# Transformer layer with two feed-forwards, attention and long-convolution mixing

A Trainium2 kernel in raw Bass, and a series of changes to it. Each change is traced through the code, then its result is given.

The kernel keeps the residual transposed in SBUF and takes it through a gated feed-forward, a mixing stage of four attention heads with a long convolution, a second feed-forward and a final norm. Weight tiles are numbered 0 to 167. The sync engine loads each into one of four `raw` slots, the scalar engine copies it to a high part, the vector engine subtracts to get the low part, and the tensor engine forms three products per block. The semaphores `w_hi_made`, `w_split` and `w_used` count tiles, and `raw_landed` counts 16 per tile in each slot, so each engine waits for a tile number. Many SBUF buffers share bytes, and their order in time is kept by these counts and by further semaphores for each stage.

## The inputs

The reference program's inputs, by name, type and shape:

~~~text
x: float32 [1, 512, 1024]
rel_bias: float32 [32, 4]
ffn1_norm: float32 [1, 1024]
ffn1_w_gate: float32 [1, 1024, 2816]
ffn1_w_up: float32 [1, 1024, 2816]
ffn1_w_down: float32 [1, 2816, 1024]
mix_norm: float32 [1, 1024]
w_in: float32 [1, 1024, 3072]
lambda_q1: float32 [1, 64]
lambda_k1: float32 [1, 64]
lambda_q2: float32 [1, 64]
lambda_k2: float32 [1, 64]
diff_subln: float32 [1, 128]
hy_conv_w: float32 [1, 3, 1536]
hy_conv_b: float32 [1, 1536]
hy_f_w1: float32 [1, 33, 64]
hy_f_b1: float32 [1, 64]
hy_f_w2: float32 [1, 64, 64]
hy_f_b2: float32 [1, 64]
hy_f_w3: float32 [1, 64, 64]
hy_f_b3: float32 [1, 64]
hy_f_w4: float32 [1, 64, 1024]
hy_f_freq: float32 [1, 64]
hy_bias: float32 [1, 512]
hy_out_norm: float32 [1, 512]
w_out: float32 [1, 1024, 1024]
ffn2_norm: float32 [1, 1024]
ffn2_w_gate: float32 [1, 1024, 2816]
ffn2_w_up: float32 [1, 1024, 2816]
ffn2_w_down: float32 [1, 2816, 1024]
final_norm: float32 [1024]
~~~

## The kernel

This version passes the check below. Parts that the changes do not touch are left out, as marked.

~~~python
from contextlib import ExitStack
import math
import numpy as np
import concourse.bass as bass
from concourse import mybir
F32 = mybir.dt.float32
F32R = mybir.dt.float32r
ALU = mybir.AluOpType
ACT = mybir.ActivationFunctionType
AX = mybir.AxisListType
P = 128
D = 1024
S = 512
FF = 2816
KD = D // P
NF = FF // P
NT = S // P
HEADS = 4
DK = 64
NG = 4
D_ATT = 512
D_HY = 512
EMB = 33
FO = 64
BUCKETS = 32
EPS = 1e-6
LAMBDA_INIT = 0.8 - 0.6 * math.exp(0.0)
CHUNKS = [(0, 8), (8, 8), (16, 6)]
SLAB = 53128
RAW = 4
SPLIT = 2
N_FF1 = 0
N_DOWN1 = N_FF1 + 2 * NF
N_MIX = N_DOWN1 + 3 * KD
N_OUT = N_MIX + 6 * HEADS
N_FF2 = N_OUT + KD
N_DOWN2 = N_FF2 + 2 * NF
N_END = N_DOWN2 + 3 * KD
assert all(n % RAW == 0 for n in (N_DOWN1, N_MIX, N_OUT, N_FF2, N_DOWN2, N_END))
MIX_BANK = (4, 5, 4, 3, 5, 4, 5, 4)
X_BANKS = (3, 4, 5, 6)
OUT_TILES = [(0, 0), (0, 1), (0, 2), (1, 0), (1, 1), (1, 2), (0, 3), (1, 3)]
OUT_DONE = [OUT_TILES.index((1, pair)) for pair in range(4)]
OUT_BANKS = [(3, 6), (2, 7), (0, 1), (4, 5)]
FQ = S // 2
FORWARD_BANKS = [(0, 1, 4, 5), (6, 7, 3, 2)]
LONG_BANKS = (0, 1, 4, 5)
COLS = {}
_at = 0
for _name, _n in (("ffn1_norm", KD), ("mix_norm", KD), ("ffn2_norm", KD), ("final_norm", KD),
                  ("conv_w", 36), ("conv_b", 12), ("hy_bias", NG), ("hy_out_norm", NG),
                  ("subln", 1)):
    COLS[_name] = _at
    _at += _n
NCOLS = _at
TWO_PI_PARTS = (6.28125, round((2 * math.pi - 6.28125) * 2**21) / 2**21)
TWO_PI_PARTS += (2 * math.pi - sum(TWO_PI_PARTS),)
ROUND = 12582912.0
def build(nc, a, out):
    ctx = ExitStack()
    with ctx:
        def sem(name):
            return ctx.enter_context(nc.semaphore(name))
        slab = ctx.enter_context(nc.sbuf_tensor("slab", [P, SLAB], F32))
        base = (nc.sbuf_base - SLAB * 4 + 31) // 32 * 32
        top = [base]
        def place(name, shape, dt=F32, at=None):
            size = 4 * int(np.prod(shape[1:]))
            if at is None:
                at = top[0]
                top[0] += (size + 31) // 32 * 32
            t = nc.alloc_sbuf_tensor_at(name, shape, dt, offset=at)
            return t, at
        resid, _ = place("resid", [P, KD, S])
        x_hi, x_hi_at = place("x_hi", [P, KD, S], F32R)
        x_lo, x_lo_at = place("x_lo", [P, KD, S], F32R)
        raw, _ = place("raw", [P, RAW, 8, P])
        w_hi, _ = place("w_hi", [P, SPLIT, 8, P], F32R)
        w_lo, _ = place("w_lo", [P, SPLIT, 8, P], F32R)
        ident, _ = place("ident", [P, P])
        ones, _ = place("ones", [P, P])
        halves, _ = place("halves", [P, P])
        cols, _ = place("cols", [P, NCOLS])
        eps, _ = place("eps", [P, 1])
        rinv, _ = place("rinv", [P, S])
        ssq, _ = place("ssq", [P, S])
        lam_in, _ = place("lam_in", [P, 4, DK])
        lam, _ = place("lam", [P, 8])
        mix_r, _ = place("mix_r", [P, 48])
        soft, _ = place("soft", [P, 8])
        mlp_c, _ = place("mlp_c", [FO, 4])
        k_hi, _ = place("k_hi", [P, S], F32R)
        cos_t, _ = place("cos_t", [P, NT, FQ])
        sin_t, _ = place("sin_t", [P, NT, FQ])
        cos_i, _ = place("cos_i", [P, 2, S])
        sin_i, _ = place("sin_i", [P, 2, S])
        act3, _ = place("act3", [FO, S])
        silu, silu_at = place("silu", [P, 2, S])
        mlp_u, tmp2_at = place("mlp_u", [FO, S])
        mlp_k, _ = place("mlp_k", [FO, S])
        _, vec_at = place("vec_room", [P, 2, S])
        hid_at = top[0]
        h_hi, _ = place("h_hi", [P, NF, S], F32R)
        h_lo, _ = place("h_lo", [P, NF, S], F32R)
        assert top[0] <= base + SLAB * 4, top[0] - base - SLAB * 4
        end = top[0]
        top[0] = hid_at
        hsum, hsum_at = place("hsum", [P, NT, S])
        hdiff, _ = place("hdiff", [P, NT, S])
        bias_w = S + 3 * P
        bias, bias_at = place("bias", [P, 2, bias_w])
        q_t, q_t_at = place("q_t", [P, S])
        k_t, k_t_at = place("k_t", [P, S])
        v_t, _ = place("v_t", [P, S])
# ... lines 115 to 127 left out
        logit, _ = place("logit", [P, 2, S], at=silu_at)
        prob, _ = place("prob", [P, 2, S], at=tmp2_at)
        conv, _ = place("conv", [P, 2, S], at=vec_at)
        vec, _ = place("vec", [HEADS, 2 * S], at=vec_at)
        decay, _ = place("decay", [P, NT, S], at=attn_at)
        decay_b, _ = place("decay_b", [P, S], at=attn_t_at)
        w4, _ = place("w4", [FO, 2 * D_HY], at=att_o_at)
        spec_p, _ = place("spec_p", [P, NT, S], at=attn_at)
        spec_q, _ = place("spec_q", [P, NT, S], at=attn_t_at)
        prod, _ = place("prod", [P, 8, S], at=hsum_at)
        sig, _ = place("sig", [P, 4, S], at=x_lo_at)
        even, _ = place("even", [P, 4, S], at=x_hi_at)
        row0, _ = place("row0", [1, 2, S], at=silu_at)
        hy_o, _ = place("hy_o", [P, NG, S], at=hsum_at + 4 * NT * S)
        kern_p, _ = place("kern_p", [P, NT, S], at=x_hi_at + 4 * 4 * S)
        kern_q, _ = place("kern_q", [P, NT, S], at=x_lo_at + 4 * 4 * S)
        x_nat, _ = place("x_nat", [P, NT, D], at=hid_at)
        late_at = hid_at + 4 * (2 * NF - 7) * S
        z_t, _ = place("z_t", [EMB, S], at=late_at)
        w1, _ = place("w1", [EMB, FO], at=late_at + 4 * S)
        w2, _ = place("w2", [FO, FO], at=late_at + 4 * (S + FO))
        act_a, _ = place("act_a", [FO, 2, S], at=late_at + 4 * 2 * S)
        w3, _ = place("w3", [FO, FO], at=late_at + 4 * 4 * S)
        rel, _ = place("rel", [BUCKETS, HEADS], at=late_at + 4 * (4 * S + FO))
        onehot, _ = place("onehot", [BUCKETS, 2 * S], at=late_at + 4 * 5 * S)
        ma_hi, _ = place("ma_hi", [P, HEADS, S], F32R, at=q_t_at)
        ma_lo, _ = place("ma_lo", [P, HEADS, S], F32R, at=tmp2_at)
        mh_hi, _ = place("mh_hi", [P, NG, S], F32R, at=attn_at)
        mh_lo, _ = place("mh_lo", [P, NG, S], F32R, at=attn_t_at)
        squares, _ = place("squares", [P, HEADS, S], at=x_hi_at)
# ... lines 158 to 161 left out
        bank = [ctx.enter_context(nc.psum_tensor(f"bank{i}", [P, S], F32)) for i in range(8)]
        vec_dram = nc.dram_tensor("vec_dram", [HEADS, 2 * S], F32, kind="Internal").ap()
# ... lines 164 to 194 left out
        mix_wide = sem("mix_wide")
        mix_sq, mix_col_sum, mix_root, mix_inv, mix_spread, mix_scaled, mix_hi_made, mix_split = (
            sem(n) for n in ("mix_sq", "mix_col_sum", "mix_root", "mix_inv", "mix_spread", "mix_scaled",
                             "mix_hi_made", "mix_split"))
        fin_set, fin_turned, col_sum, col_root, rcol_set, out_even, out_odd = (
            sem(n) for n in ("fin_set", "fin_turned", "col_sum", "col_root", "rcol_set", "out_even", "out_odd"))
        dve_chain = sem("dve_chain")
        def wait(eng, s, count):
            if not (isinstance(count, int) and count <= 0):
                eng.wait_ge(s, count)
        def number(n0, stride=0, i=0):
            return n0 + i * stride if stride else n0
        def col(name, k=0):
            return cols[:, COLS[name] + k:COLS[name] + k + 1]
        def back_to_front(ap):
            return bass.AP(ap.tensor, ap.offset + P - 1, [ap.ap[0], [P, NT], [-1, P]])
        GAIN = ["ffn1_norm", "mix_norm", "ffn2_norm", "final_norm"]
        N_STAGE = [0, N_DOWN1, N_OUT, N_DOWN2]
        PER_BLOCK = [0, 3, 1, 3]
        block = ctx.enter_context(nc.Block())
        @block.sync
        def _(sp):
            def load(src, kb, n0, stride=0, i=0):
                slot = n0 % RAW
                wait(sp, w_split, number(n0 - RAW + 1, stride, i))
                dst = raw[:, slot, 0:kb, :]
                if src.shape[1] != kb:
                    dst = dst.rearrange("p (k j) c -> p k (j c)", j=2)
                sp.dma_start(dst, src).then_inc(raw_landed[slot], 16)
            def others():
                sp.dma_start(z_t[:], a["c_z"]).then_inc(mlp_landed, 16)
                sp.dma_start(w1[:], a["hy_f_w1"][0]).then_inc(mlp_landed, 16)
                with nc.allow_non_contiguous_dma(reason="columns of constants"):
                    for k, name in enumerate(("hy_f_b1", "hy_f_b2", "hy_f_b3", "hy_f_freq")):
                        sp.dma_start(mlp_c[:, k:k + 1], a[name].rearrange("o f -> f o")).then_inc(mlp_landed, 16)
                    sp.dma_start(w2[:], a["hy_f_w2"][0]).then_inc(mlp_landed, 16)
                    sp.dma_start(w3[:], a["hy_f_w3"][0]).then_inc(mlp_landed, 16)
                    for name, key in (("mix_norm", "mix_norm"), ("ffn2_norm", "ffn2_norm"),
                                      ("conv_b", "hy_conv_b"), ("hy_bias", "hy_bias"), ("hy_out_norm", "hy_out_norm"),
                                      ("subln", "diff_subln")):
                        src = a[key].rearrange("o (k p) -> p (o k)", p=P)
                        sp.dma_start(cols[:, COLS[name]:COLS[name] + src.shape[1]], src).then_inc(cols_landed, 16)
                    sp.dma_start(cols[:, COLS["final_norm"]:COLS["final_norm"] + KD],
                                  a["final_norm"].rearrange("(k p) -> p k", p=P)).then_inc(cols_landed, 16)
                    for t in range(3):
                        sp.dma_start(cols[:, COLS["conv_w"] + 12 * t:COLS["conv_w"] + 12 * (t + 1)],
                                      a["hy_conv_w"][0, t].rearrange("(k p) -> p k", p=P)).then_inc(cols_landed, 16)
                for k, name in enumerate(("lambda_q1", "lambda_k1", "lambda_q2", "lambda_k2")):
                    sp.dma_start(lam_in[:, k, :], a[name].to_broadcast([P, DK])).then_inc(lam_landed, 16)
                sp.dma_start(rel[:], a["rel_bias"]).then_inc(late_landed, 16)
                sp.dma_start(onehot[:], a["c_onehot"]).then_inc(late_landed, 16)
                sp.dma_start(cos_t[:], a["c_cos"].rearrange("(t p) f -> p t f", p=P)).then_inc(dft_landed, 16)
                sp.dma_start(sin_t[:], a["c_sin"].rearrange("(t p) f -> p t f", p=P)).then_inc(dft_landed, 16)
                sp.dma_start(cos_i[:], a["c_cos_i"].rearrange("(t p) f -> p t f", p=P)).then_inc(dft_landed, 16)
                sp.dma_start(sin_i[:], a["c_sin_i"].rearrange("(t p) f -> p t f", p=P)).then_inc(dft_landed, 16)
            def gate_up(wg, wu, n_first):
                g = wg.rearrange("(k p) f -> p k f", p=P)
                u = wu.rearrange("(k p) f -> p k f", p=P)
                def body(i):
                    for b in range(2):
                        load(g[:, :, bass.ds((i * 2 + b) * P, P)], KD, n_first + 2 * b, 4, i)
                        load(u[:, :, bass.ds((i * 2 + b) * P, P)], KD, n_first + 2 * b + 1, 4, i)
                body(0)
                if n_first == N_FF1:
                    others()
                with sp.Fori(1, NF // 2) as i:
                    body(i)
            def down(wd, n_first):
                w = wd.rearrange("(k p) d -> p k d", p=P)
                with sp.Fori(0, 2) as i:
                    for j in range(4):
                        for c, (k0, kb) in enumerate(CHUNKS):
                            load(w[:, k0:k0 + kb, bass.ds((i * 4 + j) * P, P)], kb, n_first + 3 * j + c, 12, i)
            x = a["x"][0].rearrange("(t p) d -> p t d", p=P)
            for k in range(4):
                sp.dma_start(x_nat[:, :, 2 * k * P:2 * (k + 1) * P], x[:, :, 2 * k * P:2 * (k + 1) * P]).then_inc(x_landed[k], 16)
            gate_up(a["ffn1_w_gate"][0], a["ffn1_w_up"][0], N_FF1)
            down(a["ffn1_w_down"][0], N_DOWN1)
            w = a["w_in"][0].rearrange("(k p) f -> p k f", p=P)
            for h in range(HEADS):
                for m in range(6):
                    load(w[:, :, m * D_ATT + h * P:m * D_ATT + (h + 1) * P], KD, N_MIX + 6 * h + m)
            w = a["w_out"][0].rearrange("(k p) f -> p k f", p=P)
            for n, (part, pair) in enumerate(OUT_TILES):
                load(w[:, 4 * part:4 * part + 4, 2 * pair * P:2 * (pair + 1) * P], KD, N_OUT + n)
            gate_up(a["ffn2_w_gate"][0], a["ffn2_w_up"][0], N_FF2)
            down(a["ffn2_w_down"][0], N_DOWN2)
            o = out[0].rearrange("(t p) d -> p t d", p=P)
            for t in range(NT):
                for half, scaled in enumerate((out_even, out_odd)):
                    sp.wait_ge(scaled, t + 1)
                    at = slice(4 * half * P, 4 * (half + 1) * P)
                    sp.dma_start(o[:, t, at], o_nat[:, t, at]).then_inc(stored, 16)
            sp.wait_ge(stored, 16 * 2 * NT)
        @block.gpsimd
        def _(pool):
# ... lines 291 to 297 left out
            def squares(s):
                wait(pool, ssq_summed, s)
                nc.gpsimd.memset(ssq[:], 0.0).then_inc(ssq_added, 1)
                with pool.Fori(0, KD // 2) as i:
                    for b in range(2):
                        pool.wait_ge(resid_sq, number(KD * s + b + 1, 2, i))
                        pool.wait_ge(ssq_added, number((KD + 1) * s + b + 1, 2, i))
                        nc.gpsimd.tensor_tensor(ssq[:], ssq[:], sq[:, b, :], ALU.add).then_inc(ssq_added, 1)
            squares(0)
# ... lines 307 to 309 left out
            pool.wait_ge(vec_stored, 16)
            pool.wait_ge(w_used, N_MIX)
            nc.gpsimd.memset(zpad[:], 0.0).then_inc(pads_set, 1)
            for h in range(HEADS):
# ... lines 314 to 316 left out
            def own(ins):
                chain[0] += 1
                ins.then_inc(pool_chain, 1)
                pool.wait_ge(pool_chain, chain[0])
            chain = [0]
            combine = nc.gpsimd.tensor_tensor
            for f in range(2):
# ... lines 324 to 333 left out
                if f == 0:
                    pool.wait_ge(prod_set, 2)
                    combine(row0[:, 1, :], prod[0:1, 1, :], prod[0:1, 3, :], ALU.subtract).then_inc(prod_read, 1)
                combine(spec_q[:, 2 * f, :], near, far, ALU.subtract)
                ins = combine(spec_q[:, 2 * f + 1, :], near, far, ALU.add)
# ... lines 339 to 344 left out
            squares(2)
            squares(3)
        @block.scalar
        def _(act):
            act.dma_start(ident[:], a["c_ident"]).then_inc(ident_landed, 16)
            with nc.allow_non_contiguous_dma(reason="columns of constants"):
                act.dma_start(cols[:, COLS["ffn1_norm"]:COLS["ffn1_norm"] + KD],
                              a["ffn1_norm"].rearrange("o (k p) -> p (o k)", p=P)).then_inc(gain_landed, 16)
            def split(kb, n0, stride=0, i=0):
                slot, half = n0 % RAW, n0 % SPLIT
                act.wait_ge(raw_landed[slot], number(16 * (n0 // RAW + 1), 16 * stride // RAW, i))
                wait(act, w_used, number(n0 - SPLIT + 1, stride, i))
                nc.scalar.copy(w_hi[:, half, 0:kb, :], raw[:, slot, 0:kb, :]).then_inc(w_hi_made, 1)
            def resid_block(s, j, stride=0, i=0):
                at = number(j, stride, i)
                act.wait_ge(resid_set, number(KD * s + j + 1, stride, i))
                wait(act, ssq_added, number((KD + 1) * s + j, stride, i))
                nc.scalar.activation(sq[:, j % 2, :], resid[:, at, :], ACT.Square).then_inc(resid_sq, 1)
                if s < 3:
                    nc.scalar.activation(x_hi[:, at, :], resid[:, at, :], ACT.Copy,
                                         scale=cols[:, bass.ds(at + COLS[GAIN[s]], 1)]).then_inc(x_hi_made, 1)
            def root(s):
                act.wait_ge(ssq_summed, s + 1)
                nc.scalar.activation(rinv[:], bank[7][:], ACT.Sqrt, bias=eps[:], scale=1.0 / D).then_inc(root_made, 1)
            def mlp_sin(k):
                act.wait_ge(mlp_arg, k + 1)
                nc.scalar.activation(act3[:] if k == 2 else act_a[:, k, :], mlp_u[:], ACT.Sin).then_inc(mlp_act, 1)
            def gate_up(ffn, n_first, i, first=False, other=None):
                for b in range(2):
                    f0 = NF * ffn + b
# ... lines 375 to 380 left out
                    if early:
                        root(2 * ffn)
                        split(8, n + 2, 4, i)
                    act.wait_ge(gate_scaled, number(f0 + 1, 2, i))
                    wait(act, h_made, number(f0 - 1, 2, i))
                    nc.scalar.activation(silu[:, b, :], bank[b][:], ACT.Silu).then_inc(gate_act, 1)
                    split(8, n + (3 if early else 2), 4, i)
                    act.wait_ge(h_made, number(f0 + 1, 2, i))
                    nc.scalar.copy(h_hi[:, number(b, 2, i), :], bank[2 + b][:]).then_inc(h_hi_made, 1)
            def down(s, i, last=False):
                for j in range(4):
                    for c in range(3):
                        if not (last and j == 3 and c == 2):
                            split(CHUNKS[(c + 1) % 3][1], N_STAGE[s] + 3 * j + c + 1, 12, i)
                    resid_block(s, j, 4, i)
# ... lines 396 to 406 left out
            with act.Fori(0, 2) as i:
                down(1, i)
            act.wait_ge(w_used, N_MIX)
            act.dma_start(decay[:], a["c_decay"].rearrange("(t p) c -> p t c", p=P)).then_inc(filt_landed, 16)
            act.dma_start(decay_b[:], a["c_decay0"]).then_inc(filt_landed, 16)
            act.dma_start(w4[:], a["hy_f_w4"][0]).then_inc(filt_landed, 16)
            def exps(h, qb):
                for c in range(2):
                    n = 2 * (NT * h + qb) + c
                    act.wait_ge(max_set, n + 1)
                    wait(act, attn_set, NT * h + qb)
                    nc.scalar.activation(prob[:, c, :], logit[:, c, :], ACT.Exp, bias=soft[:, c:c + 1],
                                         scale=-1.0, accum_out=soft[:, 2 + c:3 + c]).then_inc(prob_set, 1)
            def tap(h, m):
                act.wait_ge(proj_read, 6 * h + 3 + m + 1)
                if m:
                    wait(act, vx_set, h)
                dst = x0c[:, h, :] if m == 0 else conv[:, m - 1, :]
                nc.scalar.activation(dst, zpad[:, m, 1:S + 1], ACT.Identity, bias=col("conv_b", 4 * m + h),
                                     scale=col("conv_w", 12 + 4 * m + h)).then_inc(tap_set, 1)
            def turned_values(h):
                act.wait_ge(vx_turned, h + 1)
                nc.scalar.copy(vx_nat[:, :, h * P:(h + 1) * P],
                               bank[7][:].rearrange("p (t c) -> p t c", t=NT)).then_inc(vx_nat_set, 1)
            def attended(h):
                for kt in range(NT):
                    act.wait_ge(attn_turned, NT * h + kt + 1)
                    nc.scalar.copy(attn_t[:, kt, :], bank[4 + kt % 2][:]).then_inc(attn_t_set, 1)
                act.wait_ge(pv_sum, h + 1)
                nc.scalar.copy(att_o[:, h, :].rearrange("p (t q) -> p t q", t=NT), back_to_front(bank[6][:])).then_inc(att_o_set, 1)
            for h in range(HEADS):
                n = N_MIX + 6 * h
# ... lines 439 to 451 left out
                for m, (hi, src) in enumerate(((q_hi, q_t), (k_hi, k_t))):
                    act.wait_ge(proj_read, 6 * h + m + 1)
                    nc.scalar.copy(hi[:], src[:]).then_inc(qk_hi_made, 1)
                act.wait_ge(v_turned, h + 1)
                nc.scalar.copy(v_nat[:], bank[7][:].rearrange("p (t c) -> p t c", t=NT)).then_inc(v_set, 1)
                split(8, n + 4)
                exps(h, 0)
# ... lines 459 to 464 left out
            def mix_square(k):
                act.wait_ge(att_o_set if k < 4 else hy_o_set, k % 4 + 1)
                src, dst = (att_o, squares) if k < 4 else (hy_o, squares_h)
                nc.scalar.activation(dst[:, k % 4, :], src[:, k % 4, :], ACT.Square).then_inc(mix_sq, 1)
            def mix_rms(part):
                act.wait_ge(mix_col_sum, (3, 4, 8)[part])
                at, n = ((0, 12), (12, 4), (16, 32))[part]
                src = bank[4][:, 0:n] if part == 2 else bank[7][:, at:at + n]
                nc.scalar.activation(mix_r[:, at:at + n], src, ACT.Sqrt, bias=eps[:],
                                     scale=1.0 / (64 if part == 2 else P)).then_inc(mix_root, 1)
            def mix_widen(g):
                act.wait_ge(mix_inv, 3)
                few = mix_r[:, 16 + 8 * g:24 + 8 * g]
                nc.scalar.copy(squares_h[:, g, :].rearrange("p (c w) -> p c w", w=64),
                               bass.AP(few.tensor, few.offset, [few.ap[0], [1, 8], [0, 64]])).then_inc(mix_wide, 1)
            def mix_hi(k):
                act.wait_ge(mix_scaled, k + 1)
                dst, gain = (ma_hi[:, k, :], col("subln")) if k < 4 else (mh_hi[:, k - 4, :], col("hy_out_norm", k - 4))
                src = att_o[:, k, :] if k < 4 else hy_o[:, k - 4, :]
                nc.scalar.activation(dst, src, ACT.Copy, scale=gain).then_inc(mix_hi_made, 1)
            exps(3, 3)
            tap(3, 2)
            def kernel_even(k):
                act.wait_ge(kern_sum, k + 1)
                nc.scalar.copy(sig[:, k, :], bank[2 * (k % 2)][:]).then_inc(kern_even, 1)
            def forward_even(f):
                for k in range(2):
                    act.wait_ge(dft_sum, 4 * f + 2 * k + 1)
                    nc.scalar.copy(even[:, 2 * f + k, :], bank[FORWARD_BANKS[f][2 * k]][:]).then_inc(spec_even, 1)
            split(8, N_OUT + 1)
            kernel_even(0)
# ... lines 496 to 530 left out
            down(3, 0)
            down(3, 1, last=True)
            act.wait_ge(col_sum, NT)
            nc.scalar.activation(rcol[:, 0:NT], bank[7][:, 0:NT], ACT.Sqrt, bias=eps[:], scale=1.0 / D).then_inc(col_root, 1)
            act.wait_ge(rcol_set, 1)
            for t in range(NT):
                act.wait_ge(fin_turned, 2 * t + 1)
                nc.scalar.activation(o_nat[:, t, 0:4 * P], bank[2 * t][:], ACT.Copy, scale=rcol[:, 4 + t:5 + t]).then_inc(out_even, 1)
        @block.vector
        def _(dve):
            links = [0]
            def link(ins):
                links[0] += 1
                ins.then_inc(dve_chain, 1)
                dve.wait_ge(dve_chain, links[0])
            def split(kb, n0, stride=0, i=0):
                slot, half = n0 % RAW, n0 % SPLIT
                dve.wait_ge(w_hi_made, number(n0 + 1, stride, i))
                nc.vector.tensor_tensor(w_lo[:, half, 0:kb, :], raw[:, slot, 0:kb, :],
                                        w_hi[:, half, 0:kb, :].bitcast(F32), ALU.subtract).then_inc(w_split, 1)
            def resid_add(s, j, stride=0, i=0):
                at = number(j, stride, i)
                per = PER_BLOCK[s]
                if s == 2:
                    dve.wait_ge(w_used, N_OUT + OUT_DONE[j // 2] + 1)
                    acc = bank[OUT_BANKS[j // 2][j % 2]][:]
                else:
                    dve.wait_ge(w_used, number(N_STAGE[s] + per * (j + 1), per * stride, i))
                    acc = bank[4 + j % 2][:]
                if s == 2:
                    ins = nc.vector.tensor_tensor(resid[:, at, :], resid[:, at, :], acc, ALU.add)
                else:
                    ins = nc.vector.scalar_tensor_tensor(resid[:, at, :], acc, 0.5, resid[:, at, :], ALU.mult, ALU.add)
                ins.then_inc(resid_set, 1)
            def resid_split(s, j, stride=0, i=0):
                at = number(j, stride, i)
                dve.wait_ge(x_hi_made, number(KD * s + j + 1, stride, i))
                nc.vector.scalar_tensor_tensor(x_lo[:, at, :], resid[:, at, :], cols[:, bass.ds(at + COLS[GAIN[s]], 1)],
                                               x_hi[:, at, :].bitcast(F32), ALU.mult, ALU.subtract).then_inc(x_split, 1)
            def invert(s):
                dve.wait_ge(root_made, s + 1)
                nc.vector.reciprocal(rinv[:], rinv[:]).then_inc(rinv_made, 1)
                dve.wait_ge(rinv_made, s + 1)
            def mlp_argument(k):
                def turn(part):
                    link(nc.vector.scalar_tensor_tensor(mlp_u[:], mlp_k[:], -part, mlp_u[:], ALU.mult, ALU.add))
                def argument():
                    if k == 0:
                        dve.wait_ge(mlp_landed, 16 * 8)
                    dve.wait_ge(mlp_sum, k + 1)
                    link(nc.vector.tensor_scalar(mlp_u[:], bank[6][0:FO, :], mlp_c[:, k:k + 1], mlp_c[:, 3:4], ALU.add, ALU.mult))
                    link(nc.vector.tensor_scalar(mlp_k[:], mlp_u[:], 0.5 / math.pi, ROUND, ALU.mult, ALU.add))
                def turns():
                    link(nc.vector.tensor_scalar(mlp_k[:], mlp_k[:], ROUND, None, ALU.subtract))
                    turn(TWO_PI_PARTS[0])
                def rest():
                    turn(TWO_PI_PARTS[1])
                    turn(TWO_PI_PARTS[2])
                def clamp():
                    nc.vector.tensor_scalar(mlp_u[:], mlp_u[:], 3.1415925, -3.1415925, ALU.min, ALU.max).then_inc(mlp_arg, 1)
                return argument, turns, rest, clamp
            def gate_up(ffn, n_first, i, first=False, other=()):
                other = list(other) + [lambda: None] * 4
                for b in range(2):
# ... lines 595 to 599 left out
                    if early:
                        split(8, n + 2, 4, i)
                        invert(2 * ffn)
                    dve.wait_ge(w_used, number(n + 1, 4, i))
                    nc.vector.tensor_tensor(bank[b][:], bank[b][:], rinv[:], ALU.mult).then_inc(gate_scaled, 1)
                    if not early:
                        split(8, n + 2, 4, i)
                    other[2 * b]()
                    dve.wait_ge(w_used, number(n + 2, 4, i))
                    nc.vector.tensor_tensor(bank[2 + b][:], bank[2 + b][:], rinv[:], ALU.mult).then_inc(up_scaled, 1)
                    if early:
                        split(8, n + 3, 4, i)
                    dve.wait_ge(gate_act, number(f0 + 1, 2, i))
                    dve.wait_ge(up_scaled, number(f0 + 1, 2, i))
                    nc.vector.tensor_tensor(bank[2 + b][:], bank[2 + b][:], silu[:, b, :], ALU.mult).then_inc(h_made, 1)
                    dve.wait_ge(h_hi_made, number(f0 + 1, 2, i))
                    at = number(b, 2, i)
                    nc.vector.tensor_tensor(h_lo[:, at, :], bank[2 + b][:], h_hi[:, at, :].bitcast(F32),
                                            ALU.subtract).then_inc(h_split, 1)
                    other[2 * b + 1]()
            def down(s, i, last=False):
                for j in range(4):
                    for c in range(3):
# ... lines 623 to 627 left out
                    else:
                        at = number(j, 4, i)
                        dve.wait_ge(resid_set, number(KD * s + j + 1, 4, i))
                        nc.vector.tensor_scalar(x_fin[:, at, :], resid[:, at, :],
                                                cols[:, bass.ds(at + COLS["final_norm"], 1)], None, ALU.mult).then_inc(fin_set, 1)
            dve.wait_ge(gain_landed, 16)
            for j in range(KD + 1):
                if j == 3:
                    split(8, 0)
                if j < KD:
                    dve.wait_ge(x_turned, j + 1)
                    nc.vector.tensor_copy(resid[:, j, :], bank[X_BANKS[j % 4]][:]).then_inc(resid_set, 1)
                if j:
                    dve.wait_ge(resid_set, j)
# ... lines 642 to 656 left out
            def minus_lambda():
                dve.wait_ge(lam_exp, 1)
                link(nc.vector.tensor_tensor(lam[:, 4:5], lam[:, 3:4], lam[:, 2:3], ALU.subtract))
                link(nc.vector.tensor_scalar(lam[:, 5:6], lam[:, 4:5], LAMBDA_INIT, None, ALU.subtract))
            def project(h, m, dst):
                n = 6 * h + m
                dve.wait_ge(w_used, N_MIX + n + 1)
                src, r = bank[n % 2][:], rinv[:]
                if m == 0:
                    src, r = (x.rearrange("p (t q) -> p t q", t=NT) for x in (src, r))
                    dst = back_to_front(dst)
                nc.vector.tensor_tensor(dst, src, r, ALU.mult).then_inc(proj_read, 1)
            def split_qk(h, m):
                dve.wait_ge(qk_hi_made, 2 * h + m + 1)
                lo, src, hi = ((q_lo, q_t, q_hi), (k_lo, k_t, k_hi))[m]
                nc.vector.tensor_tensor(lo[:], src[:], hi[:].bitcast(F32), ALU.subtract).then_inc(qk_split, 1)
            def filters(t):
                dve.wait_ge(filt_sum, 2 * t + 2)
                f, b = bank[4 + 2 * (t % 2)][:], bank[5 + 2 * (t % 2)][:]
                back = prob[:, 0, :]
                wait(dve, filt_set, 2 * t)
                nc.vector.tensor_tensor(hdiff[:, t, :], f, decay[:, t, :], ALU.mult).then_inc(filt_read, 1)
                nc.vector.tensor_tensor(back, b, decay_b[:] if t == 0 else decay[:, t, :], ALU.mult).then_inc(filt_read, 1)
                dve.wait_ge(filt_read, 2 * t + 2)
                nc.vector.tensor_tensor(hsum[:, t, :], hdiff[:, t, :], back, ALU.add).then_inc(filt_set, 1)
                nc.vector.tensor_tensor(hdiff[:, t, :], hdiff[:, t, :], back, ALU.subtract).then_inc(filt_set, 1)
            def logits(h, qb):
                if qb == 0:
                    dve.wait_ge(bias_landed[h % 2], 16 * (h // 2 + 1))
                for c in range(2):
# ... lines 687 to 690 left out
                    nc.vector.scalar_tensor_tensor(logit[:, c, :], bank[2 + c][:], -(DK ** -0.5), near,
                                                   ALU.mult, ALU.subtract).then_inc(logit_set, 1)
                for c in range(2):
                    n = 2 * (NT * h + qb) + c
# ... lines 695 to 705 left out
            def taps(h, m):
                dst = x0c[:, h, :] if m == 0 else conv[:, m - 1, :]
                dve.wait_ge(tap_set, 3 * h + m + 1)
                link(nc.vector.scalar_tensor_tensor(dst, zpad[:, m, 0:S], col("conv_w", 4 * m + h), dst, ALU.mult, ALU.add))
                link(nc.vector.scalar_tensor_tensor(dst, zpad[:, m, 2:S + 2], col("conv_w", 24 + 4 * m + h), dst, ALU.mult, ALU.add))
            def values(h):
                taps(h, 2)
                nc.vector.tensor_tensor(vx[:, h, :], conv[:, 0, :], conv[:, 1, :], ALU.mult).then_inc(vx_set, 1)
# ... lines 714 to 754 left out
            def mix_invert(part):
                at, n = ((0, 12), (12, 4), (16, 32))[part]
                dve.wait_ge(mix_root, part + 1)
                nc.vector.reciprocal(mix_r[:, at:at + n], mix_r[:, at:at + n]).then_inc(mix_inv, 1)
            def mix_scale(k):
                dve.wait_ge(mix_spread, k + 1)
                dst = att_o[:, k, :] if k < 4 else hy_o[:, k - 4, :]
                nc.vector.scalar_tensor_tensor(dst, dst, (1.0 - LAMBDA_INIT) if k < 4 else 1.0, bank[MIX_BANK[k]][:],
                                               ALU.mult, ALU.mult).then_inc(mix_scaled, 1)
            def mix_lo(k):
                dve.wait_ge(mix_hi_made, k + 1)
                src, hi, lo, gain = ((att_o[:, k, :], ma_hi[:, k, :], ma_lo[:, k, :], col("subln")) if k < 4 else
                                     (hy_o[:, k - 4, :], mh_hi[:, k - 4, :], mh_lo[:, k - 4, :], col("hy_out_norm", k - 4)))
                nc.vector.scalar_tensor_tensor(lo, src, gain, hi.bitcast(F32), ALU.mult, ALU.subtract).then_inc(mix_split, 1)
            def long_out(g):
                dve.wait_ge(long_sum, g + 1)
# ... lines 771 to 808 left out
            def mult(dst, x, y):
                return nc.vector.tensor_tensor(dst, x, y, ALU.mult)
            for f in range(2):
# ... lines 812 to 849 left out
                nc.vector.tensor_tensor(spec_p[:, 2 * f, :], near_a, far_a, ALU.add)
                nc.vector.tensor_tensor(spec_p[:, 2 * f + 1, :], near_a, far_a, ALU.subtract).then_inc(spec_set, 1)
                dve.wait_ge(spec_set, f + 1)
            for g in range(NG):
# ... lines 854 to 874 left out
            with dve.Fori(1, NF // 2) as i:
                gate_up(1, N_FF2, i)
            down(3, 0)
            down(3, 1, last=True)
            dve.wait_ge(col_root, 1)
            nc.vector.reciprocal(rcol[:, 4:8], rcol[:, 0:4]).then_inc(rcol_set, 1)
            dve.wait_ge(rcol_set, 1)
            for t in range(NT):
                dve.wait_ge(fin_turned, 2 * t + 2)
                nc.vector.tensor_scalar(o_nat[:, t, 4 * P:], bank[2 * t + 1][:], rcol[:, 4 + t:5 + t], None, ALU.mult).then_inc(out_odd, 1)
        @block.tensor
        def _(pe):
            def tile(dst, operand, n0, stride=0, i=0, first=True, last=True, ready=None):
                half = n0 % SPLIT
                pe.wait_ge(w_split, number(n0 + 1, stride, i))
                kb = len(operand)
                for k, (hi, lo) in enumerate(operand):
                    if ready:
                        pe.wait_ge(ready[0], ready[1] + k + 1)
                    nc.tensor.matmul(dst, w_hi[:, half, k, :], hi, start=first and k == 0, stop=False)
                    nc.tensor.matmul(dst, w_hi[:, half, k, :], lo, start=False, stop=False)
                    ins = nc.tensor.matmul(dst, w_lo[:, half, k, :], hi, start=False, stop=last and k == kb - 1)
                ins.then_inc(w_used, 1)
            x_ops = [(x_hi[:, k, :], x_lo[:, k, :]) for k in range(KD)]
            h_ops = [(h_hi[:, k, :], h_lo[:, k, :]) for k in range(NF)]
            def sum_squares(s):
                pe.wait_ge(ssq_added, (KD + 1) * (s + 1))
                nc.tensor.matmul(bank[7][:], ones[:], ssq[:], start=True, stop=True).then_inc(ssq_summed, 1)
            def gate_up(ffn, n_first, i, first=False, other=None):
                for b in range(2):
                    f0 = NF * ffn + b
                    n = n_first + 2 * b
                    wait(pe, h_split, number(f0 - 1, 2, i))
                    tile(bank[b][:], x_ops, n, 4, i, ready=(x_split, 16 * ffn) if first and b == 0 else None)
                    if first and b == 0:
                        sum_squares(2 * ffn)
                    tile(bank[2 + b][:], x_ops, n + 1, 4, i)
                    if other and b == 0:
                        other()
            def down(s, i, first=False):
                for j in range(4):
                    pe.wait_ge(resid_set, number(KD * s + j - 1, 4, i))
                    for c, (k0, kb) in enumerate(CHUNKS):
                        tile(bank[4 + j % 2][:], h_ops[k0:k0 + kb], N_STAGE[s] + 3 * j + c, 12, i,
                             first=c == 0, last=c == 2,
                             ready=(h_split, NF * (s // 2) + k0) if first and j == 0 else None)
            def mlp(k):
                src = (z_t[:], act_a[:, 0, :], act_a[:, 1, :])[k]
                if k == 0:
                    pe.wait_ge(mlp_landed, 16 * 8)
                wait(pe, mlp_act, k)
                nc.tensor.matmul(bank[6][0:FO, :], (w1, w2, w3)[k][:], src, start=True, stop=True).then_inc(mlp_sum, 1)
# ... lines 927 to 946 left out
            def project(h, m):
                n = 6 * h + m
                wait(pe, proj_read, n - 1)
                tile(bank[n % 2][:], x_ops, N_MIX + n, ready=(x_split, KD) if n == 0 else None)
            def scores(h, qb):
                for c in range(2):
                    wait(pe, logit_set, 2 * (NT * h + qb) + c - 1)
                    part, block = slice(DK * c, DK * (c + 1)), slice(qb * P, (qb + 1) * P)
                    nc.tensor.matmul(bank[2 + c][:], q_hi[part, block], k_hi[part, :], start=True, stop=False)
                    nc.tensor.matmul(bank[2 + c][:], q_hi[part, block], k_lo[part, :], start=False, stop=False)
                    nc.tensor.matmul(bank[2 + c][:], q_lo[part, block], k_hi[part, :], start=False,
                                     stop=True).then_inc(score_sum, 1)
            def of_parity(t):
                at = t // 2 + 2 * P * (t % 2)
                return slice(at, at + 2 * P - 1, 2)
            def turn_values(h):
                pe.wait_ge(vx_set, h + 1)
                pe.wait_ge(v_set, min(h + 1, HEADS))
                for t in range(NT):
                    ins = nc.tensor.transpose(bank[7][:, t * P:(t + 1) * P], vx[:, h, of_parity(t)], ident[:])
                ins.then_inc(vx_turned, 1)
            def attend(h):
                pe.wait_ge(attn_set, NT * (h + 1))
                def turn(kt):
                    wait(pe, attn_t_set, NT * h + kt - 1)
                    for qb in range(NT):
                        ins = nc.tensor.transpose(bank[4 + kt % 2][:, qb * P:(qb + 1) * P],
                                                  attn[:, qb, kt * P:(kt + 1) * P], ident[:])
                    ins.then_inc(attn_turned, 1)
# ... lines 976 to 1109 left out
            def out_half(n, jj):
# ... lines 1111 to 1121 left out
                if jj:
                    ins.then_inc(w_used, 1)
            pe.wait_ge(w_split, N_OUT + 1)
            pe.wait_ge(spec_even, 4)
            out_half(0, 0)
            out_half(0, 1)
            def out_1():
                pe.wait_ge(w_split, N_OUT + 2)
                pe.wait_ge(spec_read, 2)
                out_half(1, 0)
                out_half(1, 1)
            inverse(0, between=out_1)
            inverse(1)
            pe.wait_ge(w_split, N_OUT + 3)
            pe.wait_ge(hy_o_set, 1)
            out_half(2, 0)
# ... lines 1138 to 1144 left out
            for n in range(3, KD):
                pe.wait_ge(w_split, N_OUT + n + 1)
                if n == 6:
                    pe.wait_ge(mix_scaled, 8)
# ... lines 1149 to 1157 left out
            for t in range(NT):
                for half in range(2):
# ... lines 1160 to 1165 left out
                    for j in range(4):
                        pe.wait_ge(fin_set, 4 * half + j + 1)
                        ins = nc.tensor.transpose(bank[2 * t + half][:, j * P:(j + 1) * P],
                                                  x_fin[:, 4 * half + j, t * P:(t + 1) * P], ident[:])
# ... lines 1170 to 1203 left out
_INS = ["x", "rel_bias", "ffn1_norm", "ffn1_w_gate", "ffn1_w_up", "ffn1_w_down", "mix_norm", "w_in",
# ... lines 1205 to 1207 left out
def kernel(**inputs):
# ... lines 1209 to 1213 left out
    for name in _INS + list(tables):
        x = np.ascontiguousarray(inputs[name] if name in inputs else tables[name])
        arrays[f"in_{name}"] = x
        aps[name] = nc.dram_tensor(f"in_{name}", x.shape, mybir.dt.from_np(x.dtype), kind="ExternalInput").ap()
    out = nc.dram_tensor("out_0", (1, S, D), F32, kind="ExternalOutput").ap()
# ... lines 1219 to 1222 left out
~~~

## The check

Each version is built for the chip and then run in the instruction-level simulator with its race detector on. The run must end, and the outputs must be finite and agree with the reference within bounds. A version can fail by a data race (a PSUM bank conflict among them), a semaphore race, a deadlock, NaN or inf, wrong values, a read of memory that it has not written, or a refusal by the build. The simulator fills memory that was never written with NaN and refuses most reads of bytes that still belong to an earlier tile.

## Change 1, to the kernel above

~~~diff
--- before.py
+++ after.py
@@ -90,15 +90,17 @@
         soft, _ = place("soft", [P, 8])
         mlp_c, _ = place("mlp_c", [FO, 4])
         k_hi, _ = place("k_hi", [P, S], F32R)
-        cos_t, _ = place("cos_t", [P, NT, FQ])
-        sin_t, _ = place("sin_t", [P, NT, FQ])
-        cos_i, _ = place("cos_i", [P, 2, S])
-        sin_i, _ = place("sin_i", [P, 2, S])
         act3, _ = place("act3", [FO, S])
         silu, silu_at = place("silu", [P, 2, S])
         mlp_u, tmp2_at = place("mlp_u", [FO, S])
         mlp_k, _ = place("mlp_k", [FO, S])
         _, vec_at = place("vec_room", [P, 2, S])
+        cos_t, tables_at = place("cos_t", [P, NT, FQ])
+        sin_t, _ = place("sin_t", [P, NT, FQ])
+        cos_i, _ = place("cos_i", [P, 2, S])
+        sin_i, _ = place("sin_i", [P, 2, S])
+        down_lo, _ = place("down_lo", [P, SPLIT, 8, P], F32R, at=tables_at)
+        down_hi, _ = place("down_hi", [P, SPLIT, 8, P], F32R, at=tables_at + 4 * SPLIT * 8 * P)
         hid_at = top[0]
         h_hi, _ = place("h_hi", [P, NF, S], F32R)
         h_lo, _ = place("h_lo", [P, NF, S], F32R)
@@ -204,6 +206,9 @@
                 eng.wait_ge(s, count)
         def number(n0, stride=0, i=0):
             return n0 + i * stride if stride else n0
+        def ring(n):
+            n = n if n < N_FF2 else n - N_FF2
+            return (down_hi, down_lo) if N_DOWN1 < n <= N_MIX and n != N_END - N_FF2 else (w_hi, w_lo)
         def col(name, k=0):
             return cols[:, COLS[name] + k:COLS[name] + k + 1]
         def back_to_front(ap):
@@ -243,6 +248,8 @@
                     sp.dma_start(lam_in[:, k, :], a[name].to_broadcast([P, DK])).then_inc(lam_landed, 16)
                 sp.dma_start(rel[:], a["rel_bias"]).then_inc(late_landed, 16)
                 sp.dma_start(onehot[:], a["c_onehot"]).then_inc(late_landed, 16)
+            def dft_tables():
+                sp.wait_ge(w_used, N_MIX + 1)
                 sp.dma_start(cos_t[:], a["c_cos"].rearrange("(t p) f -> p t f", p=P)).then_inc(dft_landed, 16)
                 sp.dma_start(sin_t[:], a["c_sin"].rearrange("(t p) f -> p t f", p=P)).then_inc(dft_landed, 16)
                 sp.dma_start(cos_i[:], a["c_cos_i"].rearrange("(t p) f -> p t f", p=P)).then_inc(dft_landed, 16)
@@ -274,6 +281,8 @@
             for h in range(HEADS):
                 for m in range(6):
                     load(w[:, :, m * D_ATT + h * P:m * D_ATT + (h + 1) * P], KD, N_MIX + 6 * h + m)
+                if h == 0:
+                    dft_tables()
             w = a["w_out"][0].rearrange("(k p) f -> p k f", p=P)
             for n, (part, pair) in enumerate(OUT_TILES):
                 load(w[:, 4 * part:4 * part + 4, 2 * pair * P:2 * (pair + 1) * P], KD, N_OUT + n)
@@ -354,7 +363,7 @@
                 slot, half = n0 % RAW, n0 % SPLIT
                 act.wait_ge(raw_landed[slot], number(16 * (n0 // RAW + 1), 16 * stride // RAW, i))
                 wait(act, w_used, number(n0 - SPLIT + 1, stride, i))
-                nc.scalar.copy(w_hi[:, half, 0:kb, :], raw[:, slot, 0:kb, :]).then_inc(w_hi_made, 1)
+                nc.scalar.copy(ring(n0)[0][:, half, 0:kb, :], raw[:, slot, 0:kb, :]).then_inc(w_hi_made, 1)
             def resid_block(s, j, stride=0, i=0):
                 at = number(j, stride, i)
                 act.wait_ge(resid_set, number(KD * s + j + 1, stride, i))
@@ -546,8 +555,9 @@
             def split(kb, n0, stride=0, i=0):
                 slot, half = n0 % RAW, n0 % SPLIT
                 dve.wait_ge(w_hi_made, number(n0 + 1, stride, i))
-                nc.vector.tensor_tensor(w_lo[:, half, 0:kb, :], raw[:, slot, 0:kb, :],
-                                        w_hi[:, half, 0:kb, :].bitcast(F32), ALU.subtract).then_inc(w_split, 1)
+                hi, lo = ring(n0)
+                nc.vector.tensor_tensor(lo[:, half, 0:kb, :], raw[:, slot, 0:kb, :],
+                                        hi[:, half, 0:kb, :].bitcast(F32), ALU.subtract).then_inc(w_split, 1)
             def resid_add(s, j, stride=0, i=0):
                 at = number(j, stride, i)
                 per = PER_BLOCK[s]
@@ -888,12 +898,13 @@
                 half = n0 % SPLIT
                 pe.wait_ge(w_split, number(n0 + 1, stride, i))
                 kb = len(operand)
+                hi_w, lo_w = ring(number(n0, stride, i) if isinstance(i, int) else n0)
                 for k, (hi, lo) in enumerate(operand):
                     if ready:
                         pe.wait_ge(ready[0], ready[1] + k + 1)
-                    nc.tensor.matmul(dst, w_hi[:, half, k, :], hi, start=first and k == 0, stop=False)
-                    nc.tensor.matmul(dst, w_hi[:, half, k, :], lo, start=False, stop=False)
-                    ins = nc.tensor.matmul(dst, w_lo[:, half, k, :], hi, start=False, stop=last and k == kb - 1)
+                    nc.tensor.matmul(dst, hi_w[:, half, k, :], hi, start=first and k == 0, stop=False)
+                    nc.tensor.matmul(dst, hi_w[:, half, k, :], lo, start=False, stop=False)
+                    ins = nc.tensor.matmul(dst, lo_w[:, half, k, :], hi, start=False, stop=last and k == kb - 1)
                 ins.then_inc(w_used, 1)
             x_ops = [(x_hi[:, k, :], x_lo[:, k, :]) for k in range(KD)]
             h_ops = [(h_hi[:, k, :], h_lo[:, k, :]) for k in range(NF)]
~~~

The change moves the DFT tables behind `vec_room`, lays `down_hi` and `down_lo` over them, lets `ring` choose the weight buffers by tile number, and loads the tables during the mix projections. Two things are to be checked: whether `split` and `tile` resolve `ring` to the same buffers for every tile up to and including `N_MIX`, and whether `dft_tables` writes only after the last read of `down_hi` and `down_lo`.

The constants give `N_DOWN1` = 44, `N_MIX` = 68, `N_FF2` = 100 and `N_END` = 168, so `N_END - N_FF2` is 68, the first mix tile itself. The scalar engine splits tile 68 inside `with act.Fori(0, 2) as i:`, on the second trip with j = 3 and c = 2. Its `n0` is 44 + 9 + 2 + 1 = 56, and `ring(n0)` leaves the trip out, so the halves go to `down_hi` and `down_lo`. `project(0, 0)` calls `tile` with `N_MIX + n` = 68. There `n != N_END - N_FF2` is false, and `ring(68)` returns `(w_hi, w_lo)`. Half 0 of that pair still holds tile 44, a block of `ffn1_w_down`, and tile 70 replaces it only after `w_used` reaches 69. The read is ordered and the memory is written, but the matrix is the wrong one.

`dft_tables` waits for `w_used` 69, which follows tile 67, the last tile that the first feed-forward reads from the down pair, and both parts of tile 68's split, so the table loads are in order. Head 0's queries are built from feed-forward weights, and its attention carries the error to the output.

Verdict: it gives wrong values.

Result: the version gave wrong values.

~~~text
output 0 (1, 512, 1024): relative error 2.730e-01 (under 2e-2 is asked for); farthest at (0, 437, 72): 4.96538782119751 for 0.98207688331604
~~~

## Change 2, to the kernel above

~~~diff
--- before.py
+++ after.py
@@ -90,15 +90,17 @@
         soft, _ = place("soft", [P, 8])
         mlp_c, _ = place("mlp_c", [FO, 4])
         k_hi, _ = place("k_hi", [P, S], F32R)
-        cos_t, _ = place("cos_t", [P, NT, FQ])
-        sin_t, _ = place("sin_t", [P, NT, FQ])
-        cos_i, _ = place("cos_i", [P, 2, S])
-        sin_i, _ = place("sin_i", [P, 2, S])
         act3, _ = place("act3", [FO, S])
         silu, silu_at = place("silu", [P, 2, S])
         mlp_u, tmp2_at = place("mlp_u", [FO, S])
         mlp_k, _ = place("mlp_k", [FO, S])
         _, vec_at = place("vec_room", [P, 2, S])
+        cos_t, tables_at = place("cos_t", [P, NT, FQ])
+        sin_t, _ = place("sin_t", [P, NT, FQ])
+        cos_i, _ = place("cos_i", [P, 2, S])
+        sin_i, _ = place("sin_i", [P, 2, S])
+        down_lo, _ = place("down_lo", [P, SPLIT, 8, P], F32R, at=tables_at)
+        down_hi, _ = place("down_hi", [P, SPLIT, 8, P], F32R, at=tables_at + 4 * SPLIT * 8 * P)
         hid_at = top[0]
         h_hi, _ = place("h_hi", [P, NF, S], F32R)
         h_lo, _ = place("h_lo", [P, NF, S], F32R)
@@ -204,6 +206,9 @@
                 eng.wait_ge(s, count)
         def number(n0, stride=0, i=0):
             return n0 + i * stride if stride else n0
+        def ring(n):
+            n = n if n < N_FF2 else n - N_FF2
+            return (down_hi, down_lo) if N_DOWN1 < n <= N_MIX else (w_hi, w_lo)
         def col(name, k=0):
             return cols[:, COLS[name] + k:COLS[name] + k + 1]
         def back_to_front(ap):
@@ -243,6 +248,8 @@
                     sp.dma_start(lam_in[:, k, :], a[name].to_broadcast([P, DK])).then_inc(lam_landed, 16)
                 sp.dma_start(rel[:], a["rel_bias"]).then_inc(late_landed, 16)
                 sp.dma_start(onehot[:], a["c_onehot"]).then_inc(late_landed, 16)
+            def dft_tables():
+                sp.wait_ge(w_used, N_MIX + 1)
                 sp.dma_start(cos_t[:], a["c_cos"].rearrange("(t p) f -> p t f", p=P)).then_inc(dft_landed, 16)
                 sp.dma_start(sin_t[:], a["c_sin"].rearrange("(t p) f -> p t f", p=P)).then_inc(dft_landed, 16)
                 sp.dma_start(cos_i[:], a["c_cos_i"].rearrange("(t p) f -> p t f", p=P)).then_inc(dft_landed, 16)
@@ -274,6 +281,8 @@
             for h in range(HEADS):
                 for m in range(6):
                     load(w[:, :, m * D_ATT + h * P:m * D_ATT + (h + 1) * P], KD, N_MIX + 6 * h + m)
+                if h == 0:
+                    dft_tables()
             w = a["w_out"][0].rearrange("(k p) f -> p k f", p=P)
             for n, (part, pair) in enumerate(OUT_TILES):
                 load(w[:, 4 * part:4 * part + 4, 2 * pair * P:2 * (pair + 1) * P], KD, N_OUT + n)
@@ -354,7 +363,7 @@
                 slot, half = n0 % RAW, n0 % SPLIT
                 act.wait_ge(raw_landed[slot], number(16 * (n0 // RAW + 1), 16 * stride // RAW, i))
                 wait(act, w_used, number(n0 - SPLIT + 1, stride, i))
-                nc.scalar.copy(w_hi[:, half, 0:kb, :], raw[:, slot, 0:kb, :]).then_inc(w_hi_made, 1)
+                nc.scalar.copy(ring(n0)[0][:, half, 0:kb, :], raw[:, slot, 0:kb, :]).then_inc(w_hi_made, 1)
             def resid_block(s, j, stride=0, i=0):
                 at = number(j, stride, i)
                 act.wait_ge(resid_set, number(KD * s + j + 1, stride, i))
@@ -546,8 +555,9 @@
             def split(kb, n0, stride=0, i=0):
                 slot, half = n0 % RAW, n0 % SPLIT
                 dve.wait_ge(w_hi_made, number(n0 + 1, stride, i))
-                nc.vector.tensor_tensor(w_lo[:, half, 0:kb, :], raw[:, slot, 0:kb, :],
-                                        w_hi[:, half, 0:kb, :].bitcast(F32), ALU.subtract).then_inc(w_split, 1)
+                hi, lo = ring(n0)
+                nc.vector.tensor_tensor(lo[:, half, 0:kb, :], raw[:, slot, 0:kb, :],
+                                        hi[:, half, 0:kb, :].bitcast(F32), ALU.subtract).then_inc(w_split, 1)
             def resid_add(s, j, stride=0, i=0):
                 at = number(j, stride, i)
                 per = PER_BLOCK[s]
@@ -888,12 +898,13 @@
                 half = n0 % SPLIT
                 pe.wait_ge(w_split, number(n0 + 1, stride, i))
                 kb = len(operand)
+                hi_w, lo_w = ring(number(n0, stride, i) if isinstance(i, int) else n0)
                 for k, (hi, lo) in enumerate(operand):
                     if ready:
                         pe.wait_ge(ready[0], ready[1] + k + 1)
-                    nc.tensor.matmul(dst, w_hi[:, half, k, :], hi, start=first and k == 0, stop=False)
-                    nc.tensor.matmul(dst, w_hi[:, half, k, :], lo, start=False, stop=False)
-                    ins = nc.tensor.matmul(dst, w_lo[:, half, k, :], hi, start=False, stop=last and k == kb - 1)
+                    nc.tensor.matmul(dst, hi_w[:, half, k, :], hi, start=first and k == 0, stop=False)
+                    nc.tensor.matmul(dst, hi_w[:, half, k, :], lo, start=False, stop=False)
+                    ins = nc.tensor.matmul(dst, lo_w[:, half, k, :], hi, start=False, stop=last and k == kb - 1)
                 ins.then_inc(w_used, 1)
             x_ops = [(x_hi[:, k, :], x_lo[:, k, :]) for k in range(KD)]
             h_ops = [(h_hi[:, k, :], h_lo[:, k, :]) for k in range(NF)]
~~~

The change moves the DFT tables behind `vec_room`, overlays them with `down_hi` and `down_lo`, picks weight buffers through `ring`, and issues the table loads after the first head's weight loads. Two things are to be checked: whether the table loads start only after the last read of `down_hi` and `down_lo`, and whether both `split` functions and `tile` agree on `ring` for every tile, loop iterations included.

The four tables take 4,096 bytes per partition each; `down_lo` and `down_hi` take 8,192 each from `tables_at`, exactly the same 16,384. `ring` gives the down pair to tiles 45 to 68. `project(0, 0)` reads tile 68, and its last matmul raises `w_used` to 69, the `N_MIX + 1` that `dft_tables` awaits. Matmuls complete in program order, as the Trainium skill states under "TensorE: Matmul & The Clock Gate", so all reads are over. Tiles 68 to 73 are loaded ahead of that wait, so tile 68 is not starved. The pair is next written at tile 145, whose scalar `split` waits for `w_used` 144, raised after `inverse(1)` in the tensor program.

Both `split` functions resolve the base `n0`. `down` passes 45 to 56 on either trip, so tiles 45 to 68 land in the down pair. `tile` adds an integer trip: 45 to 55 become 57 to 67, base 44 stays with `w_hi` on trip 0 and becomes 56 on trip 1, and `project` passes 68. Subtracting `N_FF2` maps 144 to 168 onto 44 to 68.

Verdict: it passes the check.

Result: the version passed the check.

## Change 3, on top of change 2

~~~diff
--- before.py
+++ after.py
@@ -363,7 +363,7 @@
                 slot, half = n0 % RAW, n0 % SPLIT
                 act.wait_ge(raw_landed[slot], number(16 * (n0 // RAW + 1), 16 * stride // RAW, i))
                 wait(act, w_used, number(n0 - SPLIT + 1, stride, i))
-                nc.scalar.copy(ring(n0)[0][:, half, 0:kb, :], raw[:, slot, 0:kb, :]).then_inc(w_hi_made, 1)
+                nc.scalar.copy(w_hi[:, half, 0:kb, :], raw[:, slot, 0:kb, :]).then_inc(w_hi_made, 1)
             def resid_block(s, j, stride=0, i=0):
                 at = number(j, stride, i)
                 act.wait_ge(resid_set, number(KD * s + j + 1, stride, i))
~~~

The change makes the scalar engine's `split` copy every raw weight tile into `w_hi`, while the vector engine's `split` and `tile` keep choosing their buffers through `ring`. Two things are to be checked: whether the high part that the vector `split` subtracts is the one signalled by `w_hi_made`, and whether the `hi_w` that `tile` multiplies holds that tile's weights for every tile number.

The scalar `split` now writes `w_hi[:, half, 0:kb, :]` for every tile and then raises `w_hi_made`. In the version it starts from, `ring` returns `(w_hi, w_lo)` for base 44 and `(down_hi, down_lo)` for 45 to 68. Scalar `down` with j = 0 and c = 0 splits 44 + 1 = 45, so that copy fills half 1 of `w_hi` and takes `w_hi_made` to 46. The vector `split` of tile 45 waits for 46, takes `hi` from `ring(45)` and reads `down_hi[:, 1, 0:8, :]`. No instruction writes through `down_hi` any more. The table loads over those bytes stand behind `w_used` 69, while `w_used` cannot exceed 45 before tile 45 is split. The operand is memory never written.

`tile` has a second fault: its `hi_w` is `down_hi` for tiles 45 to 68. It waits for `w_split` 46, which the vector subtraction of tile 45 must raise, so the vector read is met first.

Verdict: it reads memory that it has not written, or goes out of bounds.

Result: the version read memory that it had not written, or went out of bounds.

~~~text
RuntimeError: Attempt to read data for sbuf tensor down_hi_78 (id: 36) accessed memory that's uninitialized
~~~

## Change 4, to the kernel above

~~~diff
--- before.py
+++ after.py
@@ -38,7 +38,9 @@
 N_END = N_DOWN2 + 3 * KD
 assert all(n % RAW == 0 for n in (N_DOWN1, N_MIX, N_OUT, N_FF2, N_DOWN2, N_END))
 MIX_BANK = (4, 5, 4, 3, 5, 4, 5, 4)
-X_BANKS = (3, 4, 5, 6)
+X_BANKS = (4, 5, 6, 1, 3, 7, 4, 5)
+KEPT_BY_ACT = 2
+WARM = 10
 OUT_TILES = [(0, 0), (0, 1), (0, 2), (1, 0), (1, 1), (1, 2), (0, 3), (1, 3)]
 OUT_DONE = [OUT_TILES.index((1, pair)) for pair in range(4)]
 OUT_BANKS = [(3, 6), (2, 7), (0, 1), (4, 5)]
@@ -88,6 +90,7 @@
         lam, _ = place("lam", [P, 8])
         mix_r, _ = place("mix_r", [P, 48])
         soft, _ = place("soft", [P, 8])
+        x_r, _ = place("x_r", [P, 16])
         mlp_c, _ = place("mlp_c", [FO, 4])
         k_hi, _ = place("k_hi", [P, S], F32R)
         cos_t, _ = place("cos_t", [P, NT, FQ])
@@ -142,6 +145,7 @@
         kern_p, _ = place("kern_p", [P, NT, S], at=x_hi_at + 4 * 4 * S)
         kern_q, _ = place("kern_q", [P, NT, S], at=x_lo_at + 4 * 4 * S)
         x_nat, _ = place("x_nat", [P, NT, D], at=hid_at)
+        gain_rows, _ = place("gain_rows", [KD, P], at=tmp2_at)
         late_at = hid_at + 4 * (2 * NF - 7) * S
         z_t, _ = place("z_t", [EMB, S], at=late_at)
         w1, _ = place("w1", [EMB, FO], at=late_at + 4 * S)
~~~

The change replaces `X_BANKS` by a list of eight banks, adds the constants `KEPT_BY_ACT` and `WARM`, and places the buffers `x_r` and `gain_rows`. Two things are to be checked: whether each bank now reached through `X_BANKS[j % 4]` is copied into `resid` before any other matmul writes it, and whether the buffers placed after `x_r` still end within `SLAB`.

`j % 4` reaches only the first four entries: bank 4 serves j = 0 and 4, bank 5 serves 1 and 5, bank 6 serves 2 and 6, and bank 1 serves 3 and 7. The four are distinct, so the rotation keeps its period. Bank 1 is next written by gate tile 2, through `tile(bank[b][:], ...)` with b = 1. Tile 0 comes before it, into bank 0, and its `ready` makes its eight steps wait for `x_split` 1 to 8. The eighth `resid_split` waits for `x_hi_made` 8, whose `resid_block` waits for `resid_set` 8, raised by the eighth `tensor_copy` out of the banks. Matmuls run in program order, so tile 2 writes after all eight copies. Banks 4, 5 and 6 were in the old list too, each one block later, so they are now copied out no later than before.

`x_r` adds 16 × 4 = 64 bytes, a multiple of 32. The buffers from `resid` to `h_lo` summed to 212,160 bytes and now reach 212,224; `SLAB * 4` is 212,512, so the assert holds. What starts from `hid_at` shifts as one block. `gain_rows` has its own `at`, and no instruction touches it or `x_r`.

Verdict: it passes the check.

Result: the version passed the check.

## Change 5, to the kernel above

~~~diff
--- before.py
+++ after.py
@@ -90,15 +90,17 @@
         soft, _ = place("soft", [P, 8])
         mlp_c, _ = place("mlp_c", [FO, 4])
         k_hi, _ = place("k_hi", [P, S], F32R)
-        cos_t, _ = place("cos_t", [P, NT, FQ])
-        sin_t, _ = place("sin_t", [P, NT, FQ])
-        cos_i, _ = place("cos_i", [P, 2, S])
-        sin_i, _ = place("sin_i", [P, 2, S])
         act3, _ = place("act3", [FO, S])
         silu, silu_at = place("silu", [P, 2, S])
         mlp_u, tmp2_at = place("mlp_u", [FO, S])
         mlp_k, _ = place("mlp_k", [FO, S])
         _, vec_at = place("vec_room", [P, 2, S])
+        cos_t, tables_at = place("cos_t", [P, NT, FQ])
+        sin_t, _ = place("sin_t", [P, NT, FQ])
+        cos_i, _ = place("cos_i", [P, 2, S])
+        sin_i, _ = place("sin_i", [P, 2, S])
+        down_lo, _ = place("down_lo", [P, SPLIT, 8, P], F32R, at=tables_at)
+        down_hi, _ = place("down_hi", [P, SPLIT, 8, P], F32R, at=tables_at + 4 * SPLIT * 8 * P)
         hid_at = top[0]
         h_hi, _ = place("h_hi", [P, NF, S], F32R)
         h_lo, _ = place("h_lo", [P, NF, S], F32R)
~~~

The change places `cos_t`, `sin_t`, `cos_i` and `sin_i` after `vec_room` instead of after `k_hi`, and declares `down_lo` and `down_hi` over the same bytes. Two things are to be checked: whether the overlays anchored at `silu_at`, `tmp2_at` and `vec_at` stay clear of the tables at their new addresses, and whether no access through `down_lo` or `down_hi` touches the tables while they are live.

From `silu_at` lie `silu` with 4,096 bytes per partition, `mlp_u` and `mlp_k` with 2,048 each, and `vec_room` with 4,096; then `cos_t` begins. `logit` and `row0` take 4,096 from `silu_at` and end at `tmp2_at`. `prob` takes 4,096 from `tmp2_at`. `ma_lo` takes 4 × 512 × 4 = 8,192, equal to 2,048 + 2,048 + 4,096, so it ends on the last byte of `vec_room`. `conv` and `vec` take 4,096 from `vec_at` and end at the same byte. These overlays stop where the tables start. The tables sum to 16,384 bytes wherever they stand, so `hid_at` and all that is laid out from it keep their addresses.

`down_lo` covers 8,192 bytes from `tables_at` and `down_hi` the next 8,192, ending at `hid_at`. Both are given `at`, so `place` leaves `top[0]` alone. Declaring them issues no instruction: both `split` functions still work on `w_hi` and `w_lo`, `tile` reads the same two, and the loads in `others` fill the tables through their own names. The tables' bytes are touched only as tables.

Verdict: it passes the check.

Result: the version passed the check.
